# A change to a kernel

A Trainium2 kernel in raw Bass. Each change is traced through the code before it is run; then its result is given, and at the end why.

## The inputs

From the reference program:

~~~python
D_MODEL = 1024
BATCH = 1
SEQ = 512
DEPTH = 2
CONV_CH = D_MODEL // 2
CONV_WIDTH = 31
SGU_CH = D_MODEL // 2
SGU_GROUPS = 8
SGU_GROUP_CH = SGU_CH // SGU_GROUPS
SGU_CHUNK = 128
EVEN_IN = 2 * CONV_CH + 2 * SGU_CH
ATTN_GROUPS = ((128, 1), (512, 4), (2048, 16))
N_ATTN_GROUPS = len(ATTN_GROUPS)
HEADS_PER_GROUP = 8
HEAD_DIM = 128
ATTN_WIDTH = HEADS_PER_GROUP * HEAD_DIM
ODD_IN = N_ATTN_GROUPS * 3 * ATTN_WIDTH
ATTN_BLOCK = 128
ROT_DIM = HEAD_DIM // 4
ROPE_THETA = 500000.0
FFN_HIDDEN = ((-(-8 * D_MODEL // 3) + 255) // 256) * 256
N_EVEN = (DEPTH + 1) // 2
N_ODD = DEPTH // 2
DN_ALPHA = (2.0 * DEPTH) ** 0.25
DN_BETA = (8.0 * DEPTH) ** -0.25
LN_EPS = 1e-5
kernel_name = 'hybrid_conv_sgu_dilated_attn_deepnorm'
_drawn_inputs = setup_inputs
def setup_inputs(seed: int = 0) -> dict:
    key = jax.random.key(seed)
    ks = jax.random.split(key, 20)
    f32 = jnp.float32
    def nrm(k, shape, scale):
        return jax.random.normal(k, shape, f32) * scale
    x = jax.random.normal(ks[0], (BATCH, SEQ, D_MODEL), f32)
    positions = jnp.broadcast_to(jnp.arange(SEQ, dtype=jnp.int32), (BATCH, SEQ))
    ev_w_in = nrm(ks[1], (N_EVEN, D_MODEL, EVEN_IN), D_MODEL ** -0.5)
    ev_conv_w = nrm(ks[2], (N_EVEN, CONV_WIDTH, CONV_CH), CONV_WIDTH ** -0.5)
    ev_conv_b = nrm(ks[3], (N_EVEN, CONV_CH), 0.02)
    ev_conv_ln_g = 1.0 + nrm(ks[4], (N_EVEN, CONV_CH), 0.05)
    ev_conv_ln_b = nrm(ks[5], (N_EVEN, CONV_CH), 0.02)
    ev_sgu_ln_g = 1.0 + nrm(ks[6], (N_EVEN, SGU_CH), 0.05)
    ev_sgu_ln_b = nrm(ks[7], (N_EVEN, SGU_CH), 0.02)
    ev_w_spatial = nrm(ks[8], (N_EVEN, SGU_GROUPS, SGU_CHUNK, SGU_CHUNK), SGU_CHUNK ** -0.5)
    ev_b_spatial = 1.0 + nrm(ks[9], (N_EVEN, SGU_GROUPS, SGU_CHUNK), 0.1)
    ev_w_out = nrm(ks[10], (N_EVEN, CONV_CH + SGU_CH, D_MODEL), DN_BETA * (CONV_CH + SGU_CH) ** -0.5)
    od_w_qkv = nrm(ks[11], (N_ODD, D_MODEL, ODD_IN), D_MODEL ** -0.5)
    od_w_out = nrm(ks[12], (N_ODD, ATTN_WIDTH, D_MODEL), DN_BETA * ATTN_WIDTH ** -0.5)
    ffn_w_gate = nrm(ks[13], (DEPTH, D_MODEL, FFN_HIDDEN), D_MODEL ** -0.5)
    ffn_w_up = nrm(ks[14], (DEPTH, D_MODEL, FFN_HIDDEN), D_MODEL ** -0.5)
    ffn_w_down = nrm(ks[15], (DEPTH, FFN_HIDDEN, D_MODEL), DN_BETA * FFN_HIDDEN ** -0.5)
    ln_g = 1.0 + nrm(ks[16], (DEPTH, 2, D_MODEL), 0.05)
    ln_b = nrm(ks[17], (DEPTH, 2, D_MODEL), 0.02)
    return {'x': x, 'positions': positions,
            'ev_w_in': ev_w_in, 'ev_conv_w': ev_conv_w, 'ev_conv_b': ev_conv_b,
            'ev_conv_ln_g': ev_conv_ln_g, 'ev_conv_ln_b': ev_conv_ln_b,
            'ev_sgu_ln_g': ev_sgu_ln_g, 'ev_sgu_ln_b': ev_sgu_ln_b,
            'ev_w_spatial': ev_w_spatial, 'ev_b_spatial': ev_b_spatial, 'ev_w_out': ev_w_out,
            'od_w_qkv': od_w_qkv, 'od_w_out': od_w_out,
            'ffn_w_gate': ffn_w_gate, 'ffn_w_up': ffn_w_up, 'ffn_w_down': ffn_w_down,
            'ln_g': ln_g, 'ln_b': ln_b}
def setup_inputs(seed=0):
    import zlib
    import numpy as np
    out = dict(_drawn_inputs(seed))
    spreads = {}
    factors = {'ev_conv_b': 8.0,
     'ev_conv_ln_g': 6.241,
     'ev_conv_ln_b': 25.919,
     'ev_sgu_ln_g': 8.0,
     'ev_sgu_ln_b': 43.976,
     'ev_b_spatial': 3.469}
    for name, (base, spread) in spreads.items():
        noise = np.random.default_rng([zlib.crc32(name.encode()), seed]).standard_normal(out[name].shape)
        drawn = base * np.exp(spread * noise) if base else spread * noise
        out[name] = __import__('jax').numpy.asarray(drawn.astype(out[name].dtype))
    for name, factor in factors.items():
        out[name] = (out[name] * factor).astype(out[name].dtype)
    return out
~~~

## The kernel

This version passes the check below. Parts that the changes do not touch are left out, as marked.

~~~python
from contextlib import ExitStack
import numpy as np
import concourse.bass as bass
from concourse import mybir
F32 = mybir.dt.float32
F32R = mybir.dt.float32r
I32 = mybir.dt.int32
ACT = mybir.ActivationFunctionType
ALU = mybir.AluOpType
AXX = mybir.AxisListType.X
P = 128
D_MODEL = 1024
SEQ = 512
TILES = SEQ // P
KD = D_MODEL // P
CONV_CH = D_MODEL // 2
CONV_WIDTH = 31
PAD = CONV_WIDTH - 1
CC = CONV_CH // P
SGU_GROUPS = 8
GROUP_CH = CONV_CH // SGU_GROUPS
HEADS = 8
DH = 128
ROT = DH // 4
ROPE_THETA = 500000.0
NG = 3
DIL = 4
FFN = 2816
KF = FFN // P
ALPHA = 4.0 ** 0.25
EPS = 1e-5
SCALE = float(DH) ** -0.5
MASKED = -3.0e38
SLAB = 1024
RING = 4
N_IN, N_OUT, N_UP, N_DOWN, N_ATT = 16, 8, 2 * KF, KF, 72
S_IN = 0
# ... lines 38 to 40 left out
S_ATT = S_DOWN0 + N_DOWN
# ... lines 42 to 44 left out
N_SLABS = S_DOWN1 + N_DOWN
HEADS_ROUND = 2
ROUND_SLABS = 2 * (HEADS_ROUND * NG + NG)
ROUNDS_BODY = 2
TURNS = HEADS // (HEADS_ROUND * ROUNDS_BODY)
BLOCKS_A = 2 * TILES - 1
BLOCKS = BLOCKS_A + 2 * TILES
C_MASKA, C_MASKB, C_L, C_LT, C_R, C_UT, C_FREQ, C_SIGN = 0, 512, 1024, 1536, 2048, 2052, 2180, 2181
N_CONST = 2182
TWO_PI = 2.0 * np.pi
BIG = 2048.0
PI_A = (6.25, 17.0 / 512.0)
# ... lines 57 to 61 left out
ROUND_MAGIC = 1.5 * 2.0 ** 23
PI_SAFE = 3.1415925
def constant_table():
# ... lines 65 to 76 left out
    half = ROT // 2
    freq = (ROPE_THETA ** (-np.arange(0, ROT, 2, dtype=np.float64) / ROT)).astype(np.float32)
    c[:, C_FREQ] = np.tile(freq, P // half)
    c[:, C_SIGN] = np.tile(np.concatenate([-np.ones(half), np.ones(half)]), P // ROT)
    return c
def trunk(nc, x, positions, ev_w_in, ev_conv_w, ev_conv_b, ev_conv_ln_g, ev_conv_ln_b, ev_sgu_ln_g,
# ... lines 83 to 85 left out
    with ctx:
        def sb(name, shape, dt=F32, scope=ctx):
            return scope.enter_context(nc.sbuf_tensor(name, shape, dt))
        def sem(name):
            return ctx.enter_context(nc.semaphore(name))
# ... lines 91 to 112 left out
        ps = [ctx.enter_context(nc.psum_tensor(f"ps{j}", [P, 512], F32)) for j in range(8)]
# ... lines 114 to 161 left out
        w_used = sem("w_used")
# ... lines 163 to 181 left out
        xt_set = sem("xt_set")
# ... lines 183 to 210 left out
        x_gained = sem("x_gained")
        x_normed = sem("x_normed")
        x_normed_end = sem("x_normed_end")
# ... lines 214 to 244 left out
        def conv_taps(slab):
            start = 1 + 3 * (slab - 6)
            return range(max(1, start), min(CONV_WIDTH, start + 3)) if slab >= 6 else range(0)
        class Link:
            def __init__(self, eng, which):
                self.eng, self.sem, self.n = eng, which, 0
            def mark(self, ins):
                ins.then_inc(self.sem, 1)
                self.n = self.n + 1
                return self.n
            def wait(self, value=None):
                self.eng.wait_ge(self.sem, self.n if value is None else value)
        def slab_view(slab):
            def chunks(w):
                return w.rearrange("(k p) n -> p k n", p=P)
            def cols(w, c):
                return chunks(w)[:, :, c * P:(c + 1) * P]
            def square(w, k, c0):
                return chunks(w)[:, k:k + 2, c0:c0 + 512]
            def rows(w, k):
                return chunks(w)[:, k:k + 1, :]
            if slab < S_OUT0:
                s = slab - S_IN
                if s < 8:
                    return cols(ev_w_in[0], CC * (s % 2) + s // 2)
                if s < 12:
                    return square(ev_w_in[0], 2 * (s - 8), 3 * CONV_CH)
                return cols(ev_w_in[0], 2 * CC + s - 12)
            if slab < S_UP0:
                s = slab - S_OUT0
                if s < 4:
                    return square(ev_w_out[0], CC + 2 * (s % 2), 512 * (s // 2))
                return rows(ev_w_out[0], s - 4)
            if S_DOWN0 <= slab < S_ATT:
                return rows(ffn_w_down[0], slab - S_DOWN0)
            if S_OUT1 <= slab < S_UP1:
                return rows(od_w_out[0], slab - S_OUT1)
            if slab >= S_DOWN1:
                return rows(ffn_w_down[1], slab - S_DOWN1)
            raise ValueError("this slab is addressed in its loop")
        @block.sync
        def _(sp):
            def load_view(slab, turns, view):
                slot = slab % RING
                if slab >= RING:
                    sp.wait_ge(w_lo_ready, slab - RING + 1 + RING * turns)
                dst = w_stage[slot][:, :].rearrange("p (k n) -> p k n", k=view.shape[1])
                sp.dma_start(dst, view).then_inc(w_loaded[slot], 16)
            def load(slab):
                load_view(slab, 0, slab_view(slab))
            def load_ln(e, layer, which):
                if e:
                    sp.wait_ge(x_normed, 2 * (TILES - 1) * e)
                    sp.wait_ge(x_normed_end, 2 * e)
                for dst, src in ((norm_g, ln_g), (norm_b, ln_b)):
                    sp.dma_start(dst[:, :], src[layer, which:which + 1, :].partition_broadcast(P)
                                 ).then_inc(ln_loaded[e], 16)
            sp.dma_start(ident[:, :], ident_in).then_inc(ident_loaded, 16)
            for i in range(TILES):
                sp.dma_start(x_res[:, i, :], x[0, i * P:(i + 1) * P, :]).then_inc(x_loaded[i], 16)
            for slab in range(RING):
                load(slab)
            sp.dma_start(cst[:, :], const_in).then_inc(cst_loaded, 16)
            for q in range(TILES):
                sp.dma_start(pos_i[q * ROT:(q + 1) * ROT], positions[:, q * P:(q + 1) * P].partition_broadcast(ROT)
                             ).then_inc(rot_loaded, 16)
            sp.dma_start(par_rows[0:CONV_WIDTH, 0:CONV_CH], ev_conv_w[0]).then_inc(par_loaded, 16)
            for n, src in enumerate((ev_conv_b, ev_conv_ln_g, ev_conv_ln_b)):
                sp.dma_start(par_rows[4 * n:4 * n + 4, CONV_CH:CONV_CH + P],
                             src[0].rearrange("(c p) -> c p", p=P)).then_inc(par_loaded, 16)
            sp.dma_start(wsp_raw[:, :, :], ev_w_spatial[0].rearrange("h t s -> t h s")).then_inc(wsp_loaded, 16)
            sp.dma_start(sgu_g[:, :], ev_sgu_ln_g.partition_broadcast(P)).then_inc(sgu_loaded, 16)
            sp.dma_start(sgu_b[:, :], ev_sgu_ln_b.partition_broadcast(P)).then_inc(sgu_loaded, 16)
            for h in range(SGU_GROUPS):
                half = (h % 2) * GROUP_CH
                sp.dma_start(b_sp[half:half + GROUP_CH, h // 2, :],
                             ev_b_spatial[0, h:h + 1, :].partition_broadcast(GROUP_CH)).then_inc(sgu_loaded, 16)
            load_ln(0, 0, 0)
            for slab in range(RING, S_UP0):
                load(slab)
            def load_up(first, layer):
                gate_up = [w[layer].rearrange("(k p) (s n) -> p k s n", p=P, n=P) for w in (ffn_w_gate, ffn_w_up)]
                with sp.Fori(0, N_UP // RING) as t:
                    for j in range(RING):
                        load_view(first + j, t, gate_up[j % 2][:, :, 2 * t + j // 2, :])
            def load_down(first, layer, e):
                rows = ffn_w_down[layer].rearrange("(k p) n -> p k n", p=P)
                load(first)
                load(first + 1)
                load_ln(e, layer, 1)
                with sp.Fori(0, (N_DOWN - 2) // RING) as t:
                    for j in range(RING):
                        load_view(first + 2 + j, t, rows[:, bass.ds(RING * t + 2 + j, 1), :])
            load_up(S_UP0, 0)
            load_down(S_DOWN0, 0, 1)
            qkv = od_w_qkv[0].rearrange("(k p) (g r y b h d) -> p k g r y b h d", p=P, g=NG, r=3, y=TURNS,
                                        b=ROUNDS_BODY, h=HEADS_ROUND)
            values = od_w_qkv[0].rearrange("(a k p) (g r y b d) -> a p k g r y b d", a=2, p=P, g=NG, r=3, y=TURNS,
                                           b=ROUNDS_BODY)
            with sp.Fori(0, TURNS) as turn:
                passed = turn * (ROUNDS_BODY * ROUND_SLABS // RING)
                for r in range(ROUNDS_BODY):
                    slab = S_ATT + r * ROUND_SLABS
                    for h in range(HEADS_ROUND):
                        for g in range(NG):
                            for c in range(2):
                                load_view(slab, passed, qkv[:, :, g, c, turn, r, h, :])
                                slab += 1
                    for g in range(NG):
                        for a in range(2):
                            load_view(slab, passed, values[a, :, :, g, 2, turn, r, :])
                            slab += 1
            load_ln(2, 1, 0)
            for slab in range(S_OUT1, S_UP1):
                load(slab)
            load_up(S_UP1, 1)
            load_down(S_DOWN1, 1, 3)
            for i in range(TILES):
                if i < TILES - 1:
                    sp.wait_ge(x_normed, 2 * (3 * (TILES - 1) + i + 1))
                else:
                    sp.wait_ge(x_normed_end, 2 * 4)
                sp.dma_start(out[0, i * P:(i + 1) * P, :], x_res[:, i, :]).then_inc(out_stored, 16)
            sp.wait_ge(out_stored, 16 * TILES)
        @block.gpsimd
        def _(pool):
            pool.memset(ones[:, :], 1.0 / CONV_CH).then_inc(ones_set, 1)
            pool.memset(eps[:, :], EPS).then_inc(ones_set, 1)
            pool.memset(a_pad[:, :, 0:PAD], 0.0).then_inc(pad_set, 1)
            def split_low(slab, turns=0):
                pool.wait_ge(w_hi_ready, slab + 1 + RING * turns)
                pool.tensor_tensor(w_lo[slab % RING][:, :], w_stage[slab % RING][:, :],
                                   w_hi[slab % RING][:, :].bitcast(F32), ALU.subtract).then_inc(w_lo_ready, 1)
            def add_shift(e, i):
                for half in range(2):
                    xh = x_res[:, i, half * 512:(half + 1) * 512]
                    pool.wait_ge(x_gained, 2 * (e * (TILES - 1) + i) + half + 1)
                    pool.tensor_tensor(xh, xh, norm_b[:, half * 512:(half + 1) * 512], ALU.add).then_inc(x_normed, 1)
            def norm(e, following):
                if e < 3:
                    split_low(following)
                add_shift(e, 0)
                add_shift(e, 1)
                if e < 3:
                    split_low(following + 1)
                add_shift(e, 2)
                if e < 3:
                    split_low(following + 2)
                    split_low(following + 3)
            for slab in range(S_UP0):
                split_low(slab)
                for w in conv_taps(slab):
                    pool.wait_ge(tap_product, w)
                    if w > 1:
                        pool.wait_ge(tap_added, w - 1)
                    pool.tensor_tensor(acc[:, 0, :], acc[:, 0, :], mixed[:, w % 2, :], ALU.add).then_inc(tap_added, 1)
            norm(0, S_UP0)
            def feed_forward(up, down, e):
                with pool.Fori(1, N_UP // RING) as t:
                    for j in range(RING):
                        split_low(up + j, t)
                with pool.Fori(0, N_DOWN // RING) as t:
                    for j in range(RING):
                        split_low(down + j, t)
                for slab in range(down + N_DOWN // RING * RING, down + N_DOWN):
                    split_low(slab)
                norm(e, down + N_DOWN)
            feed_forward(S_UP0, S_DOWN0, 1)
            with pool.Fori(0, N_ATT // RING - 1) as t:
                for j in range(RING):
                    split_low(S_ATT + RING + j, t)
            for slab in range(S_OUT1, S_UP1):
                split_low(slab)
            norm(2, S_UP1)
            feed_forward(S_UP1, S_DOWN1, 3)
        @block.tensor
        def _(pe):
            def slab_ready(slab, turns=0):
                pe.wait_ge(w_lo_ready, slab + 1 + RING * turns)
            def columns(slab, bank, tiles=(0, TILES)):
                hi, lo = (w[slab % RING][:, :].rearrange("p (k n) -> p k n", n=P) for w in (w_hi, w_lo))
                at = slice(tiles[0] * P, tiles[1] * P)
                for k in range(KD):
                    pe.matmul(ps[bank][:, at], hi[:, k, :], xt_hi[:, k, at], start=(k == 0), stop=False)
                    pe.matmul(ps[bank][:, at], hi[:, k, :], xt_lo[:, k, at], start=False, stop=False)
                    last = pe.matmul(ps[bank][:, at], lo[:, k, :], xt_hi[:, k, at], start=False, stop=(k == KD - 1))
                return last
            def columns_behind_norm(slab, bank, e):
                pe.wait_ge(xt_set, 2 * TILES * (e + 2) - 2)
                columns(slab, bank, (0, TILES - 1))
                pe.wait_ge(xt_set, 2 * TILES * (e + 2))
                return columns(slab, bank, (TILES - 1, TILES))
            def tokens(slab, base, width, bank, t_hi, t_lo, tile, first, end):
                hi, lo = (w[slab % RING][:, base:base + width] for w in (w_hi, w_lo))
                o = ps[bank][:, 0:width]
                pe.matmul(o, t_hi[:, tile * P:(tile + 1) * P], hi, start=first, stop=False)
                pe.matmul(o, t_hi[:, tile * P:(tile + 1) * P], lo, start=False, stop=False)
                return pe.matmul(o, t_lo[:, tile * P:(tile + 1) * P], hi, start=False, stop=end)
            def turn_x(e, i):
                for half in range(2):
                    bank = ps[i + 4 * half]
                    if e and i < TILES - 1:
                        pe.wait_ge(x_normed, 2 * ((e - 1) * (TILES - 1) + i) + half + 1)
                    elif e:
                        pe.wait_ge(x_normed_end, 2 * (e - 1) + half + 1)
                    for c in range(4):
                        col = (4 * half + c) * P
                        last = pe.transpose(bank[:, c * P:(c + 1) * P], x_res[:, i, col:col + P], ident[:, :])
                    last.then_inc(xt_turned, 1)
            pe.wait_ge(ident_loaded, 16)
            for i in range(TILES):
                pe.wait_ge(x_loaded[i], 16)
                turn_x(0, i)
            def turn_parameters():
                pe.wait_ge(par_loaded, 16 * 4)
                for c in range(CC):
                    pe.transpose(ps[4][:, c * CONV_WIDTH:(c + 1) * CONV_WIDTH],
# ... lines 462 to 465 left out
                for half in range(2):
# ... lines 467 to 469 left out
                    last.then_inc(wsp_turned, 1)
            pe.wait_ge(xt_set, 2 * TILES)
            for c in range(CC):
                slab = S_IN + 2 * c
                if c >= 2:
                    pe.wait_ge(a_set, c - 1)
                for j in range(2):
                    slab_ready(slab + j)
                    columns(slab + j, 2 * (c % 2) + j).then_inc(w_used, 1)
                if c == 0:
                    turn_parameters()
            pe.wait_ge(par_set, 1)
            pe.wait_ge(wsp_set, 2)
            for s in range(4):
                slab = S_IN + 8 + s
                slab_ready(slab)
                for i in range(TILES):
# ... lines 487 to 489 left out
                    if s == 3 and i < TILES - 1:
                        last.then_inc(v_in, 1)
                last.then_inc(w_used, 1)
            for c in range(CC):
                slab = S_IN + 12 + c
                slab_ready(slab)
                if c % 2 == 0:
                    pe.wait_ge(a_set, 3 + c // 2)
                columns(slab, c).then_inc(w_used, 1)
            pe.wait_ge(v_set, TILES)
            for pair in range(CC):
# ... lines 501 to 507 left out
            def gating_rows(half):
                for s in range(2):
                    slab = S_OUT0 + 2 * half + s
                    slab_ready(slab)
                    for i in range(TILES):
                        for k in range(2):
                            row = CC + 2 * s + k
                            last = tokens(slab, 512 * k, 512, i + 4 * half, mix_hi[:, row, :], mix_lo[:, row, :],
                                          i, s == 0 and k == 0, False)
                    last.then_inc(w_used, 1)
            def both_halves(slab, t_hi, t_lo, row, i, first, end):
                for half in range(2):
                    last = tokens(slab, 512 * half, 512, i + 4 * half, t_hi[:, row, :], t_lo[:, row, :], i, first, end)
                return last
            def whole_rows(slab, t_hi, t_lo, row, first=False):
                slab_ready(slab)
                for i in range(TILES):
                    last = both_halves(slab, t_hi, t_lo, row, i, first, False)
                last.then_inc(w_used, 1)
            pe.wait_ge(u_set, CC)
            pe.wait_ge(mixlo_set, CC)
            gating_rows(0)
            pe.wait_ge(ones_set, 1)
            for c in range(CC):
                if c == 0:
                    pe.wait_ge(tap_added, CONV_WIDTH - 1)
                else:
                    pe.wait_ge(acc_set, c)
                last = pe.matmul(ps[6][:, :], ones[:, :], acc[:, c, :], start=(c == 0), stop=(c == CC - 1))
# ... lines 537 to 543 left out
            def finish_tiles(e, slab, t_hi, t_lo, row):
                for j in range(3):
                    slab_ready(slab + j)
                for i in range(TILES):
                    for j in range(3):
                        last = both_halves(slab + j, t_hi, t_lo, row + j, i, False, j == 2)
                        if i == TILES - 1:
                            last.then_inc(w_used, 1)
                    if i < TILES - 1:
                        last.then_inc(acc_done, 1)
                    if i >= 2 and e < 3:
                        turn_x(e + 1, i - 2)
                if e < 3:
                    turn_x(e + 1, 2)
                    turn_x(e + 1, 3)
            for k in range(CC):
                pe.wait_ge(mixlo_set, CC + k + 1)
                if k == 0:
                    whole_rows(S_OUT0 + 4, mix_hi, mix_lo, 0)
            finish_tiles(0, S_OUT0 + 5, mix_hi, mix_lo, 1)
            def feed_forward(layer, up, down, e):
                done = layer * KF
                def chunk(slab, t, j, first):
                    slab_ready(slab, t)
                    if first:
                        last = columns_behind_norm(slab, j, e - 1)
                    else:
                        last = columns(slab, j)
                    last.then_inc(w_used, 1)
                    slab_ready(slab + 1, t)
                    columns(slab + 1, 4 + j).then_inc(w_used, 1)
                for j in range(2):
                    chunk(up + 2 * j, 0, j, j == 0)
                with pe.Fori(1, N_UP // RING) as t:
                    for j in range(2):
                        pe.wait_ge(hid_set, done + 2 * t + j - 1)
                        chunk(up + 2 * j, t, j, False)
                for k in range(KF - 3):
                    pe.wait_ge(ht_set, done + k + 1)
                    if k == 0:
                        pe.wait_ge(hid_set, done + KF)
                    whole_rows(down + k, ht_hi, ht_lo, k, k == 0)
                pe.wait_ge(ht_set, done + KF)
                finish_tiles(e, down + KF - 3, ht_hi, ht_lo, KF - 3)
            feed_forward(0, S_UP0, S_DOWN0, 1)
            pe.wait_ge(cst_loaded, 16)
            lt = cst[:, C_LT:C_LT + TILES * P].rearrange("p (i n) -> p i n", i=TILES)
            lm = cst[:, C_L:C_L + TILES * P].rearrange("p (i n) -> p i n", i=TILES)
            with pe.Fori(0, TURNS) as turn:
                for r in range(ROUNDS_BODY):
                    rnd = turn * ROUNDS_BODY + r
                    first = S_ATT + r * ROUND_SLABS
                    passed = turn * (ROUNDS_BODY * ROUND_SLABS // RING)
                    n_qk = HEADS_ROUND * NG
                    def scores(s):
                        h, g = divmod(s, NG)
                        q, key = qk[:, s % 2, 0, :], qk[:, s % 2, 1, :]
                        pe.wait_ge(qk_set, rnd * n_qk + s + 1)
                        if h == 1 and g < 2:
                            pe.wait_ge(max_set, rnd * 2 * HEADS_ROUND + g + 1)
                        for i in range(TILES):
                            lhs = q[:, i * P:(i + 1) * P]
                            if g:
                                c = (i % 2) * 2 * P + (g - 1) * P
                                last = pe.matmul(ps[6 + i // 2][:, c:c + P], lhs, key[:, i * P:(i + 1) * P],
                                                 start=True, stop=True)
                            elif i == 0:
                                last = pe.matmul(ps[4][:, P:2 * P], lhs, key[:, 0:P], start=True, stop=True)
                            else:
                                c = (i % 2) * 2 * P
                                last = pe.matmul(ps[4 + i // 2][:, c:c + 2 * P], lhs,
                                                 key[:, (i - 1) * P:(i + 1) * P], start=True, stop=True)
                        last.then_inc(far_done if g else near_done, 1)
                    for s in range(n_qk):
                        if s >= 2:
                            pe.wait_ge(qk_copied, rnd * n_qk + s - 1)
                        for c in range(2):
                            slab = first + 2 * s + c
                            slab_ready(slab, passed)
                            if r == 0 and s == 0 and c == 0:
                                last = columns_behind_norm(slab, 0, 1)
                            else:
                                last = columns(slab, 2 * (s % 2) + c)
                            last.then_inc(w_used, 1)
                        if s:
                            scores(s - 1)
                    for g in range(NG):
                        for a in range(2):
                            slab = first + 2 * n_qk + 2 * g + a
                            slab_ready(slab, passed)
                            for i in range(TILES):
                                if a == 0 and g == 0 and i % 2 == 0:
                                    pe.wait_ge(qk_copied, rnd * n_qk + n_qk - 1 + i // 2)
                                elif a == 0 and g:
                                    pe.wait_ge(v_copied, (rnd * NG + g - 1) * TILES + i + 1)
                                cols = slice(i * P, (i + 1) * P) if g == 0 else slice(i, SEQ, DIL)
                                o = ps[i][:, 0:HEADS_ROUND * DH]
                                for k in range(4):
                                    hi, lo = (w[slab % RING][:, k * 256:(k + 1) * 256] for w in (w_hi, w_lo))
                                    t_hi, t_lo = (t[:, 4 * a + k, cols] for t in (xt_hi, xt_lo))
                                    pe.matmul(o, t_hi, hi, start=(a == 0 and k == 0), stop=False)
                                    pe.matmul(o, t_hi, lo, start=False, stop=False)
                                    last = pe.matmul(o, t_lo, hi, start=False, stop=(a == 1 and k == 3))
                                if a == 1 and i < TILES - 1:
                                    last.then_inc(v_done, 1)
                            last.then_inc(w_used, 1)
                            if g == 0 and a == 0:
                                scores(n_qk - 1)
                        if g == 1:
                            pe.wait_ge(exp_set, (rnd + 1) * 2 * HEADS_ROUND)
                            for i in range(TILES):
                                last = pe.matmul(ps[4][:, i * 16:(i + 1) * 16], lt[:, i, :],
                                                 st_far[:, :, :, :].rearrange("p a b c -> p (a b c)"),
                                                 start=True, stop=True)
                            last.then_inc(far_turned, 1)
                    pe.wait_ge(fac_set, rnd + 1)
# ... lines 660 to 664 left out
                    def turn_probs(h):
                        for q in range(4):
                            if h == 0:
                                pe.wait_ge(probs_set, rnd * HEADS_ROUND + 1)
                            else:
                                pe.wait_ge(probs_set, rnd * HEADS_ROUND + 2)
                                pe.wait_ge(pt_copied, (rnd * HEADS_ROUND + h - 1) * 4 + q + 1)
                            for b in range(4 * q, min(4 * q + 4, BLOCKS)):
                                last = pe.transpose(ps[4 + q][:, (b % 4) * P:(b % 4 + 1) * P],
                                                    probs[:, h, b * P:(b + 1) * P], ident[:, :])
                            last.then_inc(pt_done, 1)
# ... lines 676 to 707 left out
        def _(act):
            def split_high(slab, turns=0):
                act.wait_ge(w_loaded[slab % RING], 16 * (slab // RING + 1) + 16 * turns)
                if slab >= RING:
                    act.wait_ge(w_used, slab - RING + 1 + RING * turns)
                act.activation(w_hi[slab % RING][:, :], w_stage[slab % RING][:, :], ACT.Copy).then_inc(w_hi_ready, 1)
            def x_high(e, i):
                for half in range(2):
                    act.wait_ge(xt_turned, 2 * TILES * e + 2 * i + half + 1)
                    act.activation(xt_hi[:, 4 * half:4 * half + 4, i * P:(i + 1) * P],
                                   ps[i + 4 * half][:, :].rearrange("p (c n) -> p c n", n=P), ACT.Copy
                                   ).then_inc(xt_hi_set, 1)
            def norm(e, following):
                if e < 3:
                    split_high(following)
                for i in range(TILES):
                    n = e * TILES + i
                    if i == TILES - 1 and e < 3:
                        for j in range(1, RING):
                            split_high(following + j)
                    act.wait_ge(row_summed, n + 1)
                    act.activation(xt_lo[:, :, i * P:(i + 1) * P], x_res[:, i, :].rearrange("p (c n) -> p c n", n=P),
                                   ACT.Square, bias=neg_mean[:, i:i + 1], accum_out=sq_sum[:, i:i + 1]
                                   ).then_inc(ln_sq, 1)
                    act.wait_ge(ln_sq, n + 1)
                    act.activation(std[:, i:i + 1], sq_sum[:, i:i + 1], ACT.Sqrt, bias=eps[:, 0:1],
                                   scale=1.0 / D_MODEL).then_inc(ln_std, 1)
                    if i and e < 3:
                        x_high(e + 1, i - 1)
                    act.wait_ge(ln_scale, n + 1)
                    act.activation(x_res[:, i, :], x_res[:, i, :], ACT.Identity, bias=shift[:, i:i + 1],
                                   scale=rstd[:, i:i + 1]).then_inc(x_scaled, 1)
                if e < 3:
                    x_high(e + 1, TILES - 1)
            act.wait_ge(ones_set, 2)
            for i in range(TILES):
                x_high(0, i)
                if i == 1:
                    split_high(0)
            for slab in range(1, RING):
                split_high(slab)
            for n, table in enumerate((sin_t, cos_t)):
                act.wait_ge(angles_set, n + 1)
                for q in range(TILES):
                    last = act.activation(table[:, q * P:(q + 1) * P], rot_tmp[ROT * q:ROT * (q + 1), 3 - n, :], ACT.Sin)
                last.then_inc(tables_set, 1)
            def multiply_taps(slab):
                for w in conv_taps(slab):
                    if w == 1:
                        act.wait_ge(a_set, 1)
                        act.activation(acc[:, 0, :], a_pad[:, 0, 0:SEQ], ACT.Identity, scale=par[:, 0:1],
                                       bias=par[:, CC * CONV_WIDTH:CC * CONV_WIDTH + 1])
                    if w > 2:
                        act.wait_ge(tap_added, w - 2)
                    act.activation(mixed[:, w % 2, :], a_pad[:, 0, w:w + SEQ], ACT.Copy, scale=par[:, w:w + 1]
                                   ).then_inc(tap_product, 1)
            def split_and_taps(slab):
                split_high(slab)
                multiply_taps(slab)
            for c in range(CC):
                act.wait_ge(w_used, S_IN + 2 * c + 2)
                if c >= 2:
                    act.wait_ge(a_set, c - 1)
# ... lines 771 to 779 left out
            for i in range(TILES):
                if i < TILES - 1:
                    act.wait_ge(v_in, i + 1)
                else:
                    act.wait_ge(w_used, S_IN + 12)
                act.activation(v_tok[:, i, :], ps[4 + i][:, :], ACT.Gelu).then_inc(v_gelu, 1)
            split_and_taps(14)
# ... lines 787 to 790 left out
            for c in range(CC):
                act.wait_ge(w_used, S_IN + 12 + c + 1)
                act.activation(u_t[:, c, :], ps[c][:, :], ACT.Gelu).then_inc(u_set, 1)
                split_high(16 + c)
# ... lines 795 to 815 left out
            norm(0, S_UP0)
            def feed_forward(layer, up, down, e):
                done = layer * KF
                def chunk(t, j):
                    n = done + 2 * t + j
                    act.wait_ge(w_used, up + 4 * t + 2 * j + 1)
                    if not (layer == 0 and isinstance(t, int) and t + j == 0):
                        act.wait_ge(ht_set, n)
                    act.activation(hidden[:, 0, :], ps[j][:, :], ACT.Silu).then_inc(gate_set, 1)
                    split_high(up + 4 + 2 * j, t)
                    act.wait_ge(hid_set, n + 1)
                    act.activation(ht_hi[:, bass.ds(2 * t + j, 1), :], hidden[:, :, :], ACT.Copy).then_inc(hthi_set, 1)
                    split_high(up + 5 + 2 * j, t)
                for j in range(2):
                    chunk(0, j)
                with act.Fori(1, N_UP // RING) as t:
                    for j in range(2):
                        chunk(t, j)
                with act.Fori(0, (N_DOWN - RING) // RING) as t:
                    for j in range(RING):
                        split_high(down + RING + j, t)
                for slab in range(down + N_DOWN // RING * RING, down + N_DOWN):
                    split_high(slab)
                norm(e, down + N_DOWN)
            feed_forward(0, S_UP0, S_DOWN0, 1)
            with act.Fori(0, TURNS) as turn:
                for r in range(ROUNDS_BODY):
# ... lines 843 to 846 left out
                    def copy_qk(s):
                        g = s % NG
                        act.wait_ge(w_used, first + 2 * s + 2 + RING * passed)
                        for c in range(2):
                            src = ps[2 * (s % 2) + c][:, :]
# ... lines 852 to 861 left out
                    def exps(h, far):
                        n = rnd * 2 * HEADS_ROUND + 2 * h + far
                        act.wait_ge(max_set, n + 1)
                        st = st_far if far else st_near
                        for i in range(TILES):
                            if far:
                                p = probs[:, h, (BLOCKS_A + 2 * i) * P:(BLOCKS_A + 2 * i + 2) * P]
                            else:
                                p = probs[:, h, max(0, 2 * i - 1) * P:(2 * i + 1) * P]
                            last = act.activation(p, p, ACT.Exp, bias=st[:, 0, h, i:i + 1], scale=SCALE,
                                                  accum_out=st[:, 1, h, i:i + 1])
                        last.then_inc(exp_set, 1)
# ... lines 874 to 882 left out
                    for g in range(NG):
# ... lines 884 to 886 left out
                        for i in range(TILES):
                            if i < TILES - 1:
                                act.wait_ge(v_done, (rnd * NG + g) * (TILES - 1) + i + 1)
                            else:
                                act.wait_ge(w_used, slab + 2 + RING * passed)
                            act.activation(v_att[:, g, i, :], ps[i][:, 0:HEADS_ROUND * DH], ACT.Copy
                                           ).then_inc(v_copied, 1)
# ... lines 894 to 919 left out
        def _(dve):
            link = Link(dve, dve_link)
            def x_low(e, i):
                for half in range(2):
                    n = 2 * TILES * e + 2 * i + half + 1
                    dve.wait_ge(xt_hi_set, n)
                    hi = xt_hi[:, 4 * half:4 * half + 4, i * P:(i + 1) * P]
                    dve.tensor_tensor(xt_lo[:, 4 * half:4 * half + 4, i * P:(i + 1) * P],
                                      ps[i + 4 * half][:, :].rearrange("p (c n) -> p c n", n=P), hi.bitcast(F32),
                                      ALU.subtract).then_inc(xt_set, 1)
            def norm_in(e, i):
                if i < TILES - 1:
                    dve.wait_ge(acc_done, e * (TILES - 1) + i + 1)
                else:
                    dve.wait_ge(w_used, (S_UP0, S_ATT, S_UP1, N_SLABS)[e])
                for half in range(2):
                    xh = x_res[:, i, half * 512:(half + 1) * 512]
                    link.mark(dve.scalar_tensor_tensor(out=xh, in0=xh, scalar=ALPHA, in1=ps[i + 4 * half][:, :],
                                                       op0=ALU.mult, op1=ALU.add, accum_out=row_sum[:, i, half:half + 1]))
                link.wait()
                dve.tensor_scalar(neg_mean[:, i:i + 1], row_sum[:, i, 0:1], row_sum[:, i, 1:2], -1.0 / D_MODEL,
                                  ALU.add, ALU.mult).then_inc(row_summed, 1)
            def norm_scale(e, i):
                dve.wait_ge(ln_std, e * TILES + i + 1)
                link.mark(dve.reciprocal(rstd[:, i:i + 1], std[:, i:i + 1]))
                link.wait()
                dve.tensor_tensor(shift[:, i:i + 1], neg_mean[:, i:i + 1], rstd[:, i:i + 1], ALU.mult
                                  ).then_inc(ln_scale, 1)
            def norm_gain(e, i):
                if i == 0:
                    dve.wait_ge(ln_loaded[e], 32)
                dve.wait_ge(x_scaled, e * TILES + i + 1)
                for half in range(2):
                    xh, cols = x_res[:, i, half * 512:(half + 1) * 512], slice(half * 512, (half + 1) * 512)
                    ins = dve.tensor_tensor(xh, xh, norm_g[:, cols], ALU.mult)
                    if i < TILES - 1:
                        ins.then_inc(x_gained, 1)
                    else:
                        link.mark(ins)
                        link.wait()
                        dve.tensor_tensor(xh, xh, norm_b[:, cols], ALU.add).then_inc(x_normed_end, 1)
            def norm(e):
                for i in range(TILES):
                    norm_in(e, i)
                    if i:
                        norm_gain(e, i - 1)
                    norm_scale(e, i)
                    if i and e < 3:
                        x_low(e + 1, i - 1)
                norm_gain(e, TILES - 1)
                if e < 3:
                    x_low(e + 1, TILES - 1)
# ... lines 972 to 976 left out
            def turns_of(src, scale, phase):
                link.mark(dve.tensor_scalar(k, src, scale, phase, ALU.mult, ALU.add))
                link.wait()
                link.mark(dve.tensor_scalar(k, k, ROUND_MAGIC, None, ALU.add))
                link.wait()
                link.mark(dve.tensor_scalar(k, k, -ROUND_MAGIC, None, ALU.add))
                link.wait()
            def take(dst, src, part):
                link.mark(dve.scalar_tensor_tensor(out=dst, in0=k, scalar=-part, in1=src, op0=ALU.mult, op1=ALU.add))
                link.wait()
# ... lines 987 to 1011 left out
            def gate_in(c):
                dve.wait_ge(sig_set, c + 1)
                dve.tensor_tensor(a_pad[:, c, PAD:PAD + SEQ], ps[2 * (c % 2)][:, :], sig[:, c % 2, :], ALU.mult
                                  ).then_inc(a_set, 1)
# ... lines 1016 to 1101 left out
            def feed_forward(layer, e):
                done = layer * KF
                with dve.Fori(0, N_UP // RING) as t:
                    for j in range(2):
                        n = done + 2 * t + j
                        dve.wait_ge(gate_set, n + 1)
                        dve.wait_ge(w_used, (S_UP1 if layer else S_UP0) + 4 * t + 2 * j + 2)
                        dve.tensor_tensor(hidden[:, 0, :], ps[4 + j][:, :], hidden[:, 0, :], ALU.mult
                                          ).then_inc(hid_set, 1)
                        dve.wait_ge(hthi_set, n + 1)
                        dve.tensor_tensor(ht_lo[:, bass.ds(2 * t + j, 1), :], hidden[:, :, :],
                                          ht_hi[:, bass.ds(2 * t + j, 1), :].bitcast(F32), ALU.subtract
                                          ).then_inc(ht_set, 1)
                norm(e)
# ... lines 1116 to 1133 left out
                        def order(a):
                            return a.rearrange("p (m r) -> p r m", r=DIL) if g else a
                        def dst(a):
                            return a.rearrange("p (r m) -> p r m", r=DIL) if g else a
# ... lines 1138 to 1244 left out
_INS = ["x", "positions", "ev_w_in", "ev_conv_w", "ev_conv_b", "ev_conv_ln_g", "ev_conv_ln_b", "ev_sgu_ln_g",
        "ev_sgu_ln_b", "ev_w_spatial", "ev_b_spatial", "ev_w_out", "od_w_qkv", "od_w_out", "ffn_w_gate",
        "ffn_w_up", "ffn_w_down", "ln_g", "ln_b"]
def kernel(**inputs):
# ... lines 1249 to 1253 left out
    for name, value in given:
        a = np.ascontiguousarray(value)
        arrays[f"in_{name}_dram"] = a
        args.append(nc.dram_tensor(f"in_{name}_dram", a.shape, mybir.dt.from_np(a.dtype), kind="ExternalInput").ap())
    args.append(nc.dram_tensor("out_0_dram", (1, SEQ, D_MODEL), F32, kind="ExternalOutput").ap())
# ... lines 1259 to 1262 left out
~~~

## The check

Each version is built for the chip and then run in the instruction-level simulator with its race detector on. The run must end, and the outputs must be finite and agree with the reference within bounds. A version can fail by a data race, a semaphore race, a deadlock, NaN or inf, wrong values, a read of memory that it has not written, or a refusal by the build. The simulator fills memory that was never written with NaN and refuses most reads of bytes that still belong to an earlier tile. The race detector takes semaphore waits and drains, with what follows from them, as order. Queue order serves between TensorE's matmuls and transposes, except in the row-tile case below; on another engine it does not order a compute instruction's write after an earlier compute instruction's read, whatever the distance. It also counts as data races, when nothing orders them, two engines on one PSUM bank and 32-partition quadrant, reads included; two matmuls from different row tiles of one tiling mode into one bank and quadrant; and two Pool instructions in which different Q7 cores both read or both write the same 16 partitions, the cores being counted from each operand's start partition. A wait on an engine's compute instruction covers its earlier compute instructions. Most reads of SBUF or PSUM bytes last written under another tensor's name are refused, padding included.

## Change 1, to the kernel above

~~~diff
--- before.py
+++ after.py
@@ -294,8 +294,8 @@
                 load_view(slab, 0, slab_view(slab))
             def load_ln(e, layer, which):
                 if e:
-                    sp.wait_ge(x_normed, 2 * (TILES - 1) * e)
-                    sp.wait_ge(x_normed_end, 2 * e)
+                    sp.wait_ge(x_normed, 4 * e)
+                    sp.wait_ge(x_normed_end, 4 * e)
                 for dst, src in ((norm_g, ln_g), (norm_b, ln_b)):
                     sp.dma_start(dst[:, :], src[layer, which:which + 1, :].partition_broadcast(P)
                                  ).then_inc(ln_loaded[e], 16)
@@ -360,10 +360,10 @@
             load_up(S_UP1, 1)
             load_down(S_DOWN1, 1, 3)
             for i in range(TILES):
-                if i < TILES - 1:
-                    sp.wait_ge(x_normed, 2 * (3 * (TILES - 1) + i + 1))
+                if i < 2:
+                    sp.wait_ge(x_normed, 4 * 3 + 2 * i + 2)
                 else:
-                    sp.wait_ge(x_normed_end, 2 * 4)
+                    sp.wait_ge(x_normed_end, 4 * 3 + 2 * (i - 2) + 2)
                 sp.dma_start(out[0, i * P:(i + 1) * P, :], x_res[:, i, :]).then_inc(out_stored, 16)
             sp.wait_ge(out_stored, 16 * TILES)
         @block.gpsimd
@@ -378,7 +378,7 @@
             def add_shift(e, i):
                 for half in range(2):
                     xh = x_res[:, i, half * 512:(half + 1) * 512]
-                    pool.wait_ge(x_gained, 2 * (e * (TILES - 1) + i) + half + 1)
+                    pool.wait_ge(x_gained, 4 * e + 2 * i + half + 1)
                     pool.tensor_tensor(xh, xh, norm_b[:, half * 512:(half + 1) * 512], ALU.add).then_inc(x_normed, 1)
             def norm(e, following):
                 if e < 3:
@@ -386,11 +386,8 @@
                 add_shift(e, 0)
                 add_shift(e, 1)
                 if e < 3:
-                    split_low(following + 1)
-                add_shift(e, 2)
-                if e < 3:
-                    split_low(following + 2)
-                    split_low(following + 3)
+                    for j in range(1, RING):
+                        split_low(following + j)
             for slab in range(S_UP0):
                 split_low(slab)
                 for w in conv_taps(slab):
@@ -429,11 +426,21 @@
                     pe.matmul(ps[bank][:, at], hi[:, k, :], xt_lo[:, k, at], start=False, stop=False)
                     last = pe.matmul(ps[bank][:, at], lo[:, k, :], xt_hi[:, k, at], start=False, stop=(k == KD - 1))
                 return last
-            def columns_behind_norm(slab, bank, e):
-                pe.wait_ge(xt_set, 2 * TILES * (e + 2) - 2)
-                columns(slab, bank, (0, TILES - 1))
-                pe.wait_ge(xt_set, 2 * TILES * (e + 2))
-                return columns(slab, bank, (TILES - 1, TILES))
+            def columns_behind_norm(slabs, banks, e, turn=True, turns=0):
+                n = 2 * TILES * (e + 1)
+                for j in range(2):
+                    if j == 0:
+                        pe.wait_ge(xt_set, n + 4)
+                    slab_ready(slabs[j], turns)
+                    columns(slabs[j], banks[j], (0, 2))
+                    if turn:
+                        turn_x(e + 1, 2 + j)
+                for tile in (2, 3):
+                    pe.wait_ge(xt_set, n + 2 * tile + 2)
+                    for j in range(2):
+                        last = columns(slabs[j], banks[j], (tile, tile + 1))
+                        if tile == 3:
+                            last.then_inc(w_used, 1)
             def tokens(slab, base, width, bank, t_hi, t_lo, tile, first, end):
                 hi, lo = (w[slab % RING][:, base:base + width] for w in (w_hi, w_lo))
                 o = ps[bank][:, 0:width]
@@ -443,10 +450,10 @@
             def turn_x(e, i):
                 for half in range(2):
                     bank = ps[i + 4 * half]
-                    if e and i < TILES - 1:
-                        pe.wait_ge(x_normed, 2 * ((e - 1) * (TILES - 1) + i) + half + 1)
+                    if e and i < 2:
+                        pe.wait_ge(x_normed, 4 * (e - 1) + 2 * i + half + 1)
                     elif e:
-                        pe.wait_ge(x_normed_end, 2 * (e - 1) + half + 1)
+                        pe.wait_ge(x_normed_end, 4 * (e - 1) + 2 * (i - 2) + half + 1)
                     for c in range(4):
                         col = (4 * half + c) * P
                         last = pe.transpose(bank[:, c * P:(c + 1) * P], x_res[:, i, col:col + P], ident[:, :])
@@ -553,9 +560,6 @@
                         last.then_inc(acc_done, 1)
                     if i >= 2 and e < 3:
                         turn_x(e + 1, i - 2)
-                if e < 3:
-                    turn_x(e + 1, 2)
-                    turn_x(e + 1, 3)
             for k in range(CC):
                 pe.wait_ge(mixlo_set, CC + k + 1)
                 if k == 0:
@@ -563,21 +567,17 @@
             finish_tiles(0, S_OUT0 + 5, mix_hi, mix_lo, 1)
             def feed_forward(layer, up, down, e):
                 done = layer * KF
-                def chunk(slab, t, j, first):
+                def chunk(slab, t, j):
                     slab_ready(slab, t)
-                    if first:
-                        last = columns_behind_norm(slab, j, e - 1)
-                    else:
-                        last = columns(slab, j)
-                    last.then_inc(w_used, 1)
+                    columns(slab, j).then_inc(w_used, 1)
                     slab_ready(slab + 1, t)
                     columns(slab + 1, 4 + j).then_inc(w_used, 1)
-                for j in range(2):
-                    chunk(up + 2 * j, 0, j, j == 0)
+                columns_behind_norm((up, up + 1), (0, 4), e - 1)
+                chunk(up + 2, 0, 1)
                 with pe.Fori(1, N_UP // RING) as t:
                     for j in range(2):
                         pe.wait_ge(hid_set, done + 2 * t + j - 1)
-                        chunk(up + 2 * j, t, j, False)
+                        chunk(up + 2 * j, t, j)
                 for k in range(KF - 3):
                     pe.wait_ge(ht_set, done + k + 1)
                     if k == 0:
@@ -586,6 +586,8 @@
                 pe.wait_ge(ht_set, done + KF)
                 finish_tiles(e, down + KF - 3, ht_hi, ht_lo, KF - 3)
             feed_forward(0, S_UP0, S_DOWN0, 1)
+            turn_x(2, 2)
+            turn_x(2, 3)
             pe.wait_ge(cst_loaded, 16)
             lt = cst[:, C_LT:C_LT + TILES * P].rearrange("p (i n) -> p i n", i=TILES)
             lm = cst[:, C_L:C_L + TILES * P].rearrange("p (i n) -> p i n", i=TILES)
@@ -617,14 +619,13 @@
                     for s in range(n_qk):
                         if s >= 2:
                             pe.wait_ge(qk_copied, rnd * n_qk + s - 1)
-                        for c in range(2):
-                            slab = first + 2 * s + c
-                            slab_ready(slab, passed)
-                            if r == 0 and s == 0 and c == 0:
-                                last = columns_behind_norm(slab, 0, 1)
-                            else:
-                                last = columns(slab, 2 * (s % 2) + c)
-                            last.then_inc(w_used, 1)
+                        if r == 0 and s == 0:
+                            columns_behind_norm((first, first + 1), (0, 1), 1, False, passed)
+                        else:
+                            for c in range(2):
+                                slab = first + 2 * s + c
+                                slab_ready(slab, passed)
+                                columns(slab, 2 * (s % 2) + c).then_inc(w_used, 1)
                         if s:
                             scores(s - 1)
                     for g in range(NG):
@@ -723,8 +724,7 @@
                 for i in range(TILES):
                     n = e * TILES + i
                     if i == TILES - 1 and e < 3:
-                        for j in range(1, RING):
-                            split_high(following + j)
+                        split_high(following + 1)
                     act.wait_ge(row_summed, n + 1)
                     act.activation(xt_lo[:, :, i * P:(i + 1) * P], x_res[:, i, :].rearrange("p (c n) -> p c n", n=P),
                                    ACT.Square, bias=neg_mean[:, i:i + 1], accum_out=sq_sum[:, i:i + 1]
@@ -738,7 +738,9 @@
                     act.activation(x_res[:, i, :], x_res[:, i, :], ACT.Identity, bias=shift[:, i:i + 1],
                                    scale=rstd[:, i:i + 1]).then_inc(x_scaled, 1)
                 if e < 3:
+                    split_high(following + 2)
                     x_high(e + 1, TILES - 1)
+                    split_high(following + 3)
             act.wait_ge(ones_set, 2)
             for i in range(TILES):
                 x_high(0, i)
@@ -952,7 +954,7 @@
                 for half in range(2):
                     xh, cols = x_res[:, i, half * 512:(half + 1) * 512], slice(half * 512, (half + 1) * 512)
                     ins = dve.tensor_tensor(xh, xh, norm_g[:, cols], ALU.mult)
-                    if i < TILES - 1:
+                    if i < 2:
                         ins.then_inc(x_gained, 1)
                     else:
                         link.mark(ins)
~~~

### Trace

1. Hunks in order.
- `load_ln`: thresholds become `x_normed` 4e and `x_normed_end` 4e.
- Output stores: tiles 0 and 1 wait on `x_normed`, tiles 2 and 3 on `x_normed_end`.
- Pool `add_shift` and `norm`: tile 2 leaves Pool. The threshold on `x_gained` is 4e+2i+half+1, and three `split_low` calls follow tile 1.
- `columns_behind_norm`: it now takes two slabs and two banks, may call `turn_x` for tiles 2 and 3, and increments `w_used` itself.
- `turn_x`: thresholds split at i<2.
- `finish_tiles`: it loses the turns of tiles 2 and 3.
- PE `feed_forward`: slabs up and up+1 go through the new helper on banks 0 and 4, and up+2 goes through `chunk`.
- Before attention: explicit `turn_x(2, 2)` and `turn_x(2, 3)`.
- Attention: the first pair uses the helper on banks 0 and 1, without turning.
- ACT `norm`: following+1 is split before tile 3, +2 before the last `x_high`, +3 after it.
- DVE `norm_gain`: tiles 2 and 3 take the gain-and-shift path.

2. Counts per norm. Pool increments `x_normed` for two tiles by two halves, 4 per norm. DVE increments `x_normed_end` for tiles 2 and 3, 4 per norm, and `x_gained` 4 per norm.
- `load_ln(3)` waits for 12 and 12, the totals after norms 0, 1 and 2.
- `turn_x(1, 1)` waits for x_normed 3 and 4. `turn_x(1, 2)` waits for end 1 and 2, and `turn_x(1, 3)` for 3 and 4. `turn_x(3, 3)` waits for end 11 and 12.
- The stores wait for 14 and 16 on each semaphore, and 16 is the final value of four norms.
- `add_shift(3, 1)` waits for 12+2+2=16, the last `x_gained`. Each semaphore has one incrementing engine. All counts agree.

3. `xt_set`: the start gives 8 and each of norms 0, 1 and 2 adds 8. With e=0 the helper has n=8 and waits for 12, then 14 and 16. Attention passes e=1: n=16, waits 20, 22, 24. Layer 1 passes e-1=2: n=24, waits 28, 30, 32. The two increments per tile make n+4 mean tiles 0 and 1 complete in both halves, so `columns(..., (0, 2))` reads finished `xt_hi` and `xt_lo` only.

4. Does moving the turns inside the helper form a cycle? Norm 0 by hand, F=S_UP0.
- PE in `finish_tiles` at i=3 increments `w_used` for F-3, F-2 and F-1, then turns tile 1. It then waits for xt_set 12 and `slab_ready(F)`.
- ACT splits F first (needs w_used F-3). At i=2 it turns tile 1 high, then scales tile 2. DVE at i=2 runs `x_low(1, 1)`, so 12 is reached without tile 2 being turned. Pool has split F low before its adds.
- At i=3 ACT does `split_high(F+1)`, needing w_used F-2: the first of the three increments. It squares tile 3 after row_summed, then waits in `x_high(1, 2)`.
- DVE at i=3 does `norm_in(0, 3)`, then `norm_gain(0, 2)`, whose x_scaled 3 ACT gave at i=2. This yields x_normed_end 2, so PE turns tile 2 after `columns(F, 0)`. ACT is released.
- PE then needs `slab_ready(F+1)`. Pool has finished add_shift 0 and 1 and splits F+1, whose high part ACT already set. No tile 3 event is needed.
- ACT scales tile 3 on ln_scale 4, which DVE gives before `x_low(1, 2)`. DVE proceeds to `norm_gain(0, 3)`, and PE turns tile 3. ACT's `split_high(F+2)` before `x_high(1, 3)` needs w_used F-1, already counted.
- PE then waits for 14 and 16, which come from `x_low`. The chain closes with no cycle.

5. Could SP withhold F+1 or F+2? The load of F+2 waits for w_lo_ready F-1, reached before the norm. `load_ln(1, 0, 1)` comes only after slabs S_DOWN0 and S_DOWN0+1, long past norm 0. After norm 1 the following slabs are S_ATT, and `load_ln(2, 1, 0)` comes after the attention loads. `load_ln(3, 1, 1)` comes after load_up of layer 1. The SP queue does not block.

6. Norm 1 has no helper turn: `turn_x(2, 2)` and `turn_x(2, 3)` stand right after `finish_tiles(1, ...)`. The transpose order stays 0, 1, 2, 3, so `xt_turned` thresholds 16+2i+half+1 match their tiles. The call that finishes norm 2 is in left-out lines. The layer 1 call site is also left out, but `feed_forward`'s helper turns `turn_x(3, 2)` and `turn_x(3, 3)` with e=3.

7. PSUM banks. Tile 0's turn used banks 0 and 4, tile 1's banks 1 and 5. Both are read by `x_high` and `x_low`, and xt_set n+4 follows all those reads, so banks 0, 4 (feed-forward) and 0, 1 (attention) are free. Turn 2 writes banks 2 and 6. Its wait for x_normed_end of tile 2 follows `norm_in(e, 2)`, which read both accumulators. Turn 3 on banks 3 and 7 likewise follows `norm_in(e, 3)`. While ACT and DVE read a turned half in banks 2, 6, 3 or 7, PE writes 0 and 4, or 0 and 1, or the other half's bank of the same tile. `chunk(up + 2, 0, 1)` uses banks 1 and 5, freed with tile 1.

8. Does `start` for tile 2 harm tiles 0 and 1 of the same bank? By the Trainium skill's PSUM page, a starting matmul clears the written bits of the bank and quadrants, not data. The earlier columns ended with k=7 and nothing adds to them later. Between j=0 and j=1 the banks differ, so every group is complete before another starts in its bank.

9. `w_used` now rises for both slabs at tile 3. The first increment follows the last matmul of slab up into bank 0, and ACT's Silu waits up+1. The second follows bank 4's last, and DVE waits up+2. ACT reading bank 0 meets PE on bank 4, 1 or 5, not on bank 0. Slab release is also correct: tile 3 is each slab's last read of `w_hi` and `w_lo`. No wait between the partial columns asks for w_used up+1, since F+3 needs only F.

10. Attention on later turns: the xt_set waits hold already. `slab_ready(slabs[j], turns)` with `passed` precedes each bank's first write, as the two separate calls did, so bank 1 still follows the wait for first+1. The shorter time to bank 1 removes no semaphore edge. Parts of `copy_qk` are left out; its printed wait, first+2*s+2, follows both finished banks.

11. DVE on tile 2: `link.mark(ins)`, `link.wait()`, then the add of `norm_b`. That orders the same-engine write before the read, which the Vector page says the DRAIN does not. `norm_b` is loaded by ln_loaded 32, waited at i=0. The next `load_ln` waits for x_normed_end 4e, after every DVE read of both vectors, and x_normed 4e for Pool's. `Link.n` grows by 2 more marks per norm, through the same counter. The hidden attention uses of link are left out and not guessed at.

12. SBUF overlaps. ACT's Square scratch writes `xt_lo` of tile 3 while PE reads tiles 0 and 1: disjoint columns. `x_high(1, 2)` writes columns 256 to 383, also unread until 14. PE's reads of `x_res` tiles 2 and 3 precede the next norm's `acc_done` or `w_used`, so `norm_in` of the next norm is ordered behind them. Pool and DVE add `norm_b` to different tiles, and each Pool add waits for its half's `x_gained`.

13. Legality: operands are previously used forms, with 128- and 256-column slices inside one bank. No new buffer or name holds data. The closures `turn_x` and `slab_ready` exist before the first call.

14. Weighing: no printed line gives a fault. The riskiest new access is the turn of tile 3 standing behind slab up+1. It is closed by ACT's `split_high(following + 1)` before its tile 3 work and by Pool's split after tile 1. The bank reuse is closed by `pe.wait_ge(xt_set, n + 4)`. The forecast is a pass; what remains is the left-out link and attention code.

Verdict before the run: it passes the check (chance of passing: 90 in 100).

### Result

The version passed the check.

## Why change 1 passed

A near version deadlocked:

~~~text
DeadlockException: Deadlock detected!
simulate(): machine quiescent with 41 timeline(s) still parked — deadlock:
  core 0 I-165: parked on SemWait { wait: SyncWait { sync_type: semaphore, id: 162, ant_name: Some("x_normed"), wait_mode: sem_ge_imm, wait_value: Some(6), wait_reg: None }, receive_overhead_ns: 0 }
  core 0 I-2133: parked on SemWait { wait: SyncWait { sync_type: semaphore, id: 105, ant_name: Some("w_lo_ready"), wait_mode: sem_ge_imm, wait_value: Some(71), wait_reg: None }, receive_overhead_ns: 29 }
~~~

From that version to this one:

~~~diff
--- before.py
+++ after.py
@@ -295,6 +295,6 @@
             def load_ln(e, layer, which):
                 if e:
-                    sp.wait_ge(x_normed, 2 * (TILES - 1) * e)
-                    sp.wait_ge(x_normed_end, 2 * e)
+                    sp.wait_ge(x_normed, 4 * e)
+                    sp.wait_ge(x_normed_end, 4 * e)
                 for dst, src in ((norm_g, ln_g), (norm_b, ln_b)):
                     sp.dma_start(dst[:, :], src[layer, which:which + 1, :].partition_broadcast(P)
~~~

The easiest place to break was the count that `load_ln` waits for. Tile 2 left Pool's `add_shift`, so each norm now increments `x_normed` 4 times and `x_normed_end` 4 times. In this version `sp.wait_ge(x_normed, 4 * e)` asks 4 at e=1, exactly what norm 0 gives.

The near version kept `2 * (TILES - 1) * e`, which is 6 at e=1. The message shows I-165, likely SP, parked on `x_normed` with `wait_value: Some(6)`. Norm 1, which would add more, comes after the down projection. In `load_down`, `load(first)` and `load(first + 1)` precede `load_ln`, and the remaining loads follow it. With N_IN + N_OUT + N_UP = 68, slabs 68 and 69 are loaded and `w_lo_ready` stops at 70. I-2133, likely PE in `slab_ready(down + 2)`, waits for 71. That closes the cycle.

The old `x_normed_end` threshold, 2 at e=1, was met before tile 3 had read `norm_b`. Left alone it would no longer state that order itself. The load of slab 69 before `load_ln` waits for `w_lo_ready` 66, which follows PE's work behind the whole of norm 0, so the reload would likely still be ordered after that read (not run).

The deciding rule comes from the code: a `wait_ge` threshold must not exceed the increments that can occur before it. The message confirms it.

On a chip. No chip run of this version is shown, and a pass in the simulator leaves that open.

The trace in hindsight. Step 2 decided it, counting 4 increments per norm on each semaphore; its values 12 and 12 for `load_ln(3)` follow `4 * e`. Step 5 placed `load_ln(1, 0, 1)` after two down slabs, where the near version stopped, and step 11 tied both thresholds to the last reads of `norm_g` and `norm_b`. The pass settles, for the simulator, the doubt of step 4 about turning tiles 2 and 3 inside the helper, and the bank reuse of step 7. Steps 6, 10 and 11 touched left-out lines: the calls for norm 2 and layer 1, `copy_qk`, and the attention part's use of `link`. The pass settles those for the simulator too.

To carry over. When a change moves a tile's work from one engine to another and so changes how often each semaphore rises per pass, recount every wait on both semaphores, including a distant DMA queue's buffer reload, against what can be reached before that wait.
